# A change to a kernel

A Trainium2 kernel in Tile. Each change is traced through the code before it is run; then its result is given, and at the end why.

## The inputs

From the reference program:

~~~python
D_MODEL = 2048
BATCH = 1
SEQ = 256
DEPTH = 2
CHUNK = 64
EXPAND = 2
D_INNER = EXPAND * D_MODEL
HEAD_DIM = 128
N_HEADS = D_INNER // HEAD_DIM
N_LEFT_CHUNKS = 8
BAND = (N_LEFT_CHUNKS + 1) * CHUNK
REL_CLIP = 256
N_REL = 2 * REL_CLIP + 1
Q_BLOCK = 128
N_A_LAYERS = DEPTH // 2
N_B_LAYERS = DEPTH - N_A_LAYERS
EPS = 1e-6
NEG_INF = -1e30
kernel_name = "yoco_chunked_relbias_forgetting_attn"
_drawn_inputs = setup_inputs
def setup_inputs(seed: int = 0) -> dict:
    key = jax.random.key(seed)
    ks = jax.random.split(key, 16)
    f32 = jnp.float32
    d_scale = D_MODEL ** -0.5
    out_scale = 0.5 * D_INNER ** -0.5
    x = jax.random.normal(ks[0], (BATCH, SEQ, D_MODEL), f32)
    a_norm = 1.0 + 0.02 * jax.random.normal(ks[1], (N_A_LAYERS, D_MODEL), f32)
    a_w_in = d_scale * jax.random.normal(ks[2], (N_A_LAYERS, D_MODEL, 4 * D_INNER), f32)
    a_rel_bias = 0.1 * jax.random.normal(ks[3], (N_A_LAYERS, N_HEADS, N_REL), f32)
    a_w_out = out_scale * jax.random.normal(ks[4], (N_A_LAYERS, D_INNER, D_MODEL), f32)
    kv_norm = 1.0 + 0.02 * jax.random.normal(ks[5], (D_MODEL,), f32)
    kv_w = d_scale * jax.random.normal(ks[6], (D_MODEL, 2 * D_INNER), f32)
    f_w = d_scale * jax.random.normal(ks[7], (D_MODEL, N_HEADS), f32)
    f_b = jnp.linspace(1.0, 5.0, N_HEADS, dtype=f32) + 0.1 * jax.random.normal(ks[8], (N_HEADS,), f32)
    b_norm = 1.0 + 0.02 * jax.random.normal(ks[9], (N_B_LAYERS, D_MODEL), f32)
    b_w_in = d_scale * jax.random.normal(ks[10], (N_B_LAYERS, D_MODEL, 2 * D_INNER), f32)
    b_w_out = out_scale * jax.random.normal(ks[11], (N_B_LAYERS, D_INNER, D_MODEL), f32)
    final_norm = 1.0 + 0.02 * jax.random.normal(ks[12], (D_MODEL,), f32)
    return {"x": x, "a_norm": a_norm, "a_w_in": a_w_in, "a_rel_bias": a_rel_bias,
            "a_w_out": a_w_out, "kv_norm": kv_norm, "kv_w": kv_w, "f_w": f_w,
            "f_b": f_b, "b_norm": b_norm, "b_w_in": b_w_in, "b_w_out": b_w_out,
            "final_norm": final_norm}
def setup_inputs(seed=0):
    import zlib
    import numpy as np
    out = dict(_drawn_inputs(seed))
    spreads = {}
    factors = {'a_norm': 8.0,
     'a_rel_bias': 8.0,
     'kv_norm': 8.0,
     'f_w': 2.932,
     'b_norm': 8.0,
     'final_norm': 2.903}
    for name, (base, spread) in spreads.items():
        noise = np.random.default_rng([zlib.crc32(name.encode()), seed]).standard_normal(out[name].shape)
        drawn = base * np.exp(spread * noise) if base else spread * noise
        out[name] = __import__('jax').numpy.asarray(drawn.astype(out[name].dtype))
    for name, factor in factors.items():
        out[name] = (out[name] * factor).astype(out[name].dtype)
    return out
~~~

## The kernel

This version passes the check below.

~~~python
import numpy as np
from contextlib import ExitStack
import concourse.bass as bass
import concourse.tile as tile
from concourse import mybir
from concourse.masks import make_identity
from concourse._compat import with_exitstack
F32 = mybir.dt.float32
F32R = mybir.dt.float32r
AF = mybir.ActivationFunctionType
OP = mybir.AluOpType
AX = mybir.AxisListType
P = 128
S = 256
NT = S // P
D = 2048
DI = 4096
H = 32
DH = 128
CHUNK = 64
REL = 256
NREL = 2 * REL + 1
EPS = 1e-6
NEG = -1e30
SCALE = DH ** -0.5
KD = D // P
KI = DI // P
HG = 2
NG = H // HG
GC = HG * DH
UN = 512
KB = 2
SQ = 32
RAW = 5
DEPTH = 2
LATE = 8
KEPT = 5
BIG = 8
TERMS = 8
QK_STEPS = {0: 1, 1: 1, 2: 1, 3: 1, 4: 1, 5: 1, 6: 1, 7: 1}
PV_STEPS = {0: 2, 1: 2, 2: 1, 3: 1, 5: 1, 6: 1, 7: 1}
B1_STEPS = {0: 1, 1: 1, 2: 1, 3: 1, 4: 1, 5: 1, 6: 1, 7: 1}
B2_STEPS = {0: 2, 1: 1, 3: 1, 4: 1, 5: 1, 6: 1}
BO_STEPS = {i: 1 for i in range(16)}
def r32(ap):
    return ap.bitcast(F32)
@with_exitstack
def trunk(ctx, tc, x, a_norm, a_w_in, a_rel, a_w_out, kv_norm, kv_w, f_w, f_b,
          b_norm, b_w_in, b_w_out, final_norm, out):
    nc = tc.nc
    pe, act, dve, pool, sp = nc.tensor, nc.scalar, nc.vector, nc.gpsimd, nc.sync
    const = ctx.enter_context(tc.tile_pool(name="const", bufs=1))
    big = ctx.enter_context(tc.tile_pool(name="big", bufs=16))
    stream = ctx.enter_context(tc.tile_pool(name="stream", bufs=3))
    att = ctx.enter_context(tc.tile_pool(name="att", bufs=1))
    small = ctx.enter_context(tc.tile_pool(name="small", bufs=2))
    ps_acc = ctx.enter_context(tc.tile_pool(name="ps_acc", bufs=4, space=bass.MemoryType.PSUM))
    ps_at = ctx.enter_context(tc.tile_pool(name="ps_at", bufs=4, space=bass.MemoryType.PSUM))
    dram = ctx.enter_context(tc.tile_pool(name="dram", bufs=1, space=bass.MemoryType.DRAM))
    def bank(name):
        return ps_at.tile([P, 512], F32, name=name, tag="at")
    def big_tile(shape, dt, name):
        return big.tile(shape, dt, name=name, tag="big")
    xf = x.rearrange("b (t p) d -> p (b t) d", p=P)
    of = out.rearrange("b (t p) d -> p (b t) d", p=P)
    ident = const.tile([P, P], F32, name="ident")
    make_identity(nc, ident)
    gain = const.tile([P, 3 * KD], F32, name="gain")
    warm = const.tile([P, 1], F32, name="warm")
    pool.memset(warm, 0.0)
    act.activation(warm, warm, AF.Exp)
    def load_gains(norms, k0, eng):
        n = len(norms) * KD
        grow = small.tile([2 * KD, P], F32, name=f"grow{k0}", tag="grow", bufs=1)
        for i, g in enumerate(norms):
            eng.dma_start(out=grow[i * KD:(i + 1) * KD, :], in_=g.rearrange("(k p) -> k p", p=P))
        ps = bank(f"gain_ps{k0}")
        pe.transpose(ps[:, :n], grow[:n], ident[:n, :n])
        dve.tensor_copy(gain[:, k0:k0 + n], ps[:, :n])
    load_gains([a_norm], 0, act)
    GA, GKV, GB = 0, KD, 2 * KD
    triu = const.tile([P, P], F32, name="triu")
    pool.memset(triu, 1.0)
    pool.affine_select(out=triu, in_=triu, compare_op=OP.is_ge, fill=0.0, base=0,
                       pattern=[[1, P]], channel_multiplier=-1)
    ones = const.tile([P, P], F32, name="ones")
    pool.memset(ones, 1.0)
    def rstd_of(ssq, name, n=NT):
        v = small.tile([P, n], F32, name=f"v_{name}", tag="rs_v")
        dve.tensor_scalar(v, ssq, 1.0 / D, EPS, op0=OP.mult, op1=OP.add)
        sd = small.tile([P, n], F32, name=f"sd_{name}", tag="rs_sd")
        act.activation(sd, v, AF.Sqrt)
        y = small.tile([P, n], F32, name=f"y_{name}", tag="rs_y")
        dve.reciprocal(y, sd)
        r = const.tile([P, n], F32, name=f"rstd_{name}")
        e = small.tile([P, n], F32, name=f"e_{name}", tag="rs_e")
        dve.tensor_mul(e, y, y)
        dve.tensor_mul(e, e, v)
        dve.tensor_scalar(e, e, -0.5, 1.5, op0=OP.mult, op1=OP.add)
        dve.tensor_mul(r, y, e)
        if n < NT:
            return r, None
        hr = const.tile([P, n], F32, name=f"half_{name}")
        dve.tensor_scalar(hr, r, 0.5, None, op0=OP.mult)
        return r, hr
    class Stat:
        def __init__(self, name, n):
            self.hi = [big_tile([P, BIG, S], F32R, name=f"{name}h{i}") for i in range(n // BIG)]
            self.lo = [big_tile([P, BIG, S], F32R, name=f"{name}l{i}") for i in range(n // BIG)]
        def h(self, k):
            return self.hi[k // BIG][:, k % BIG, :]
        def l(self, k):
            return self.lo[k // BIG][:, k % BIG, :]
    def split_x(dst, src_ps, k, g0):
        hi, lo = dst.h(k), dst.l(k)
        gk = gain[:, g0 + k:g0 + k + 1]
        act.activation(hi, src_ps, AF.Copy, scale=gk)
        dve.scalar_tensor_tensor(lo, src_ps, gk, r32(hi), op0=OP.mult, op1=OP.subtract)
    def x_to_T(src, k0, outs):
        for c in range(0, 4, 2):
            ps = bank(f"xT_{k0 + c}")
            for i in range(2):
                for t in range(NT):
                    pe.transpose(ps[:, i * S + t * P:i * S + (t + 1) * P],
                                 src[t][:, (c + i) * P:(c + i + 1) * P], ident)
            for i in range(2):
                for dst, g0 in outs:
                    split_x(dst, ps[:, i * S:(i + 1) * S], k0 + c + i, g0)
    def mm3(acc, lhs, k, t, hi, lo, nk):
        ts = slice(t * P, (t + 1) * P)
        pe.matmul(acc[t], lhs.h(k)[:, ts], hi, start=k == 0, stop=False)
        pe.matmul(acc[t], lhs.h(k)[:, ts], lo, start=False, stop=False)
        pe.matmul(acc[t], lhs.l(k)[:, ts], hi, start=False, stop=k == nk - 1)
    class Feed:
        def __init__(self, specs):
            self.todo = ((spec, b) for spec in specs for b in range(spec["nk"] // KB))
            self.ready = []
            self.loads = []
        def load(self):
            for spec, b in self.todo:
                raw = stream.tile([P, KB, UN], F32, name=f"{spec['name']}_raw{b}", tag="raw", bufs=RAW)
                width = UN // len(spec["segs"])
                wr = spec["w"].rearrange("(k p) c -> p k c", p=P)
                for i, c in enumerate(spec["segs"]):
                    sp.dma_start(out=raw[:, :, i * width:(i + 1) * width],
                                 in_=wr[:, b * KB:(b + 1) * KB, c:c + width])
                self.loads.append((spec, b, raw))
                return
        def prepare(self):
            self.load()
            if not self.loads:
                return
            spec, b, raw = self.loads.pop(0)
            nm, h = spec["name"], b - (spec["nk"] // KB - spec["late"])
            if 0 <= h < spec["kept"]:
                both = big_tile([P, 2, KB, UN], F32R, f"{nm}_keep{b}")
                hi, lo = both[:, 0], both[:, 1]
            else:
                hi = stream.tile([P, KB, UN], F32R, name=f"{nm}_hi{b}", tag="hi")
                lo = stream.tile([P, KB, UN], F32R, name=f"{nm}_lo{b}", tag="lo")
            act.activation(hi, raw, AF.Copy)
            self.split = dve.tensor_sub(lo, raw, r32(hi))
            self.ready.append((hi, lo))
        def get(self):
            while len(self.ready) <= DEPTH:
                n = len(self.ready)
                self.prepare()
                if len(self.ready) == n:
                    break
            return self.ready.pop(0)
    def spec(name, w, segs, nk, late=0, kept=0):
        return dict(name=name, w=w, segs=segs, nk=nk, late=late, kept=kept)
    specs = []
    for g in range(NG):
        specs.append(spec(f"aqk{g}", a_w_in, [g * GC, DI + g * GC], KD))
        specs.append(spec(f"avg{g}", a_w_in, [2 * DI + g * GC, 3 * DI + g * GC], KD))
    for u in range(4):
        specs.append(spec(f"ao{u}", a_w_out, [u * UN], KI))
    for g in range(NG):
        specs.append(spec(f"bkv{g}", kv_w, [g * GC, DI + g * GC], KD))
        specs.append(spec(f"bqg{g}", b_w_in, [g * GC, DI + g * GC], KD))
    for u in range(4):
        last = u == 3
        specs.append(spec(f"bo{u}", b_w_out, [u * UN], KI, LATE if last else 0, KEPT if last else 0))
    feed = Feed(specs)
    order = iter(specs)
    def unit(lhs):
        sp_ = next(order)
        nk, nb = sp_["nk"], sp_["nk"] // KB
        acc = [ps_acc.tile([P, UN], F32, name=f"{sp_['name']}_acc{t}", tag="acc") for t in range(NT)]
        held = []
        for b in range(nb):
            hi, lo = feed.get()
            hold = b >= nb - sp_["late"]
            if hold:
                held.append((b, hi, lo))
            for j in range(KB):
                for t in range(1 if hold else NT):
                    mm3(acc, lhs, b * KB + j, t, hi[:, j], lo[:, j], nk)
            yield acc
        for b, hi, lo in held:
            for j in range(KB):
                mm3(acc, lhs, b * KB + j, 1, hi[:, j], lo[:, j], nk)
    def flip(dst, src, i):
        for j in range(P // SQ):
            dve.transpose(dst[j * SQ:(j + 1) * SQ, ..., i * SQ:(i + 1) * SQ],
                          src[i * SQ:(i + 1) * SQ, ..., j * SQ:(j + 1) * SQ])
    def evac_scaled(acc, c0, c1, rs, dst):
        for t in range(NT):
            act.activation(dst[:, t], acc[t][:, c0:c1], AF.Copy, scale=rs[:, t:t + 1])
    def split(src, tag):
        hi = att.tile(list(src.shape), F32R, name=f"{tag}h", tag=f"{tag}h")
        act.activation(hi, src, AF.Copy)
        lo = att.tile(list(src.shape), F32R, name=f"{tag}l", tag=f"{tag}l")
        dve.tensor_sub(lo, src, r32(hi))
        return hi, lo
    def dot3(out_, a, b, stop=True):
        pe.matmul(out_, a[0], b[0], start=True, stop=False)
        pe.matmul(out_, a[0], b[1], start=False, stop=False)
        pe.matmul(out_, a[1], b[0], start=False, stop=stop)
    def attention(g, bias1, bias0, qkT, vg, half, ocat):
        kh, kl = split(qkT[:, HG:], "wide")
        qh, ql = split(qkT[:, :HG, P:], "q1")
        yield
        s1p = bank("s1p")[:, :].rearrange("p (i s) -> p i s", i=HG)
        s0p = bank("s0p")[:, :HG * P].rearrange("p (i s) -> p i s", i=HG)
        for i in range(HG):
            dot3(s1p[:, i], (qh[:, i], ql[:, i]), (kh[:, i], kl[:, i]))
        for i in range(HG):
            pe.matmul(s0p[:, i], qkT[:, i, :P], qkT[:, HG + i, :P], start=True, stop=True)
        s = att.tile([P, HG, 1 + NT, P], F32, name="s", tag="s")
        sv = s.rearrange("p i c k -> p i (c k)")
        nm = small.tile([P, NT, HG], F32, name="nm")
        sm = small.tile([P, NT, HG], F32, name="sm")
        for t, sp_, s_, bias in ((1, s1p, sv[:, :, P:], bias1), (0, s0p, sv[:, :, :P], bias0)):
            dve.scalar_tensor_tensor(s_, sp_, SCALE, bias, op0=OP.mult, op1=OP.add)
            dve.tensor_reduce(nm[:, t], s_, axis=AX.X, op=OP.max, negate=True)
            for i in range(HG):
                act.activation(s_[:, i], s_[:, i], AF.Exp, bias=nm[:, t, i:i + 1],
                               accum_out=sm[:, t, i:i + 1])
            yield
        pT = att.tile([P, HG, 1 + NT, P], F32, name="pT")
        for b in range(P // SQ):
            flip(pT, s, b)
            yield
        ph, pl = split(pT[:, :, :NT].rearrange("p i c q -> p i (c q)"), "wide")
        c = small.tile([P, NT, HG], F32, name="csc")
        dve.reciprocal(c, sm)
        dve.tensor_mul(c, c, half[:, :, None].to_broadcast([P, NT, HG]))
        (vh, vl, v1), gs = vg()
        op = bank("op").rearrange("p (i s) -> p i s", i=HG)
        for i in range(HG):
            cols = slice(i * DH, (i + 1) * DH)
            dot3(op[:, i], (vh[:, cols], vl[:, cols]), (ph[:, i], pl[:, i]), False)
            pe.matmul(op[:, i, P:], v1[:, cols], pT[:, i, NT], start=False, stop=True)
        for t in range(NT):
            for i in range(HG):
                cols = slice(i * DH, (i + 1) * DH)
                act.activation(gs[:, t, cols], gs[:, t, cols], AF.Copy, scale=c[:, t, i:i + 1])
        yield
        gT = att.tile([P, HG, NT, P], F32, name="gT", tag="s")
        gsv, gTv = gs.rearrange("p t (i d) -> p t i d", d=DH), gT.rearrange("p i t q -> p t i q")
        for b in range(P // SQ):
            flip(gTv, gsv, b)
            if b % 2:
                yield
        oT = att.tile([P, HG, S], F32, name="oT", tag="pT")
        dve.tensor_mul(oT, op, gT.rearrange("p i t q -> p i (t q)"))
        h0 = g * HG
        hi = ocat.hi[h0 // BIG][:, h0 % BIG:h0 % BIG + HG, :]
        lo = ocat.lo[h0 // BIG][:, h0 % BIG:h0 % BIG + HG, :]
        act.activation(hi, oT, AF.Copy)
        dve.tensor_sub(lo, oT, r32(hi))
        yield
    def v_split(acc, c0, rs):
        hi = att.tile([P, GC], F32R, name="vh")
        lo = att.tile([P, GC], F32R, name="vl")
        v1 = att.tile([P, GC], F32, name="v1")
        src = acc[0][:, c0:c0 + GC]
        act.activation(hi, src, AF.Copy, scale=rs[:, 0:1])
        dve.scalar_tensor_tensor(lo, src, rs[:, 0:1], r32(hi), op0=OP.mult, op1=OP.subtract)
        act.activation(v1, acc[1][:, c0:c0 + GC], AF.Copy, scale=rs[:, 1:2])
        return hi, lo, v1
    def flip_rows(qkT, rows_, c0, c1):
        dst = qkT[:, c0:c1].rearrange("p c (t q) -> p t c q", t=NT)
        src = rows_.rearrange("p t (c d) -> p t c d", d=DH)[:, :, c0:c1]
        for b in range(P // SQ):
            flip(dst, src, b)
            yield
    def rows(n, name):
        return att.tile([P, NT, n], F32, name=name, tag=name)
    def heads(name):
        return att.tile([P, 2 * HG, S], F32, name=name, tag="qkT")
    def gate_from(acc, c0, half):
        gs = att.tile([P, NT, GC], F32, name="gs")
        for t in range(NT):
            th = gs[:, t]
            act.activation(th, acc[t][:, c0:c0 + GC], AF.Tanh, scale=half[:, t:t + 1])
            dve.scalar_tensor_tensor(gs[:, t], th, 1.0, acc[t][:, c0:c0 + GC], op0=OP.add, op1=OP.mult)
        return gs
    xT = Stat("xT", KD)
    xs = [big_tile([P, D], F32, name=f"x{t}") for t in range(NT)]
    ssq = const.tile([P, NT, 4], F32, name="ssq")
    def load_x(q):
        cs = slice(q * UN, (q + 1) * UN)
        for t in range(NT):
            sp.dma_start(out=xs[t][:, cs], in_=xf[:, t, cs])
        x_to_T([xs[t][:, cs] for t in range(NT)], q * 4, [(xT, GA)])
    def norm_a():
        junk = att.tile([P, UN], F32, name="junk", tag="s")
        for q in range(4):
            cs = slice(q * UN, (q + 1) * UN)
            for t in range(NT):
                dve.scalar_tensor_tensor(junk, xs[t][:, cs], 1.0, xs[t][:, cs],
                                         op0=OP.mult, op1=OP.mult, accum_out=ssq[:, t, q:q + 1])
        tot = const.tile([P, NT], F32, name="tot")
        dve.tensor_reduce(tot, ssq, axis=AX.X, op=OP.add)
        return rstd_of(tot, "a")
    def first():
        for q in range(1, 4):
            load_x(q)
            yield
            yield
    load_x(0)
    ahead = first()
    oA = Stat("oA", KI)
    side = None
    def side_a(g, accs):
        tb = att.tile([P, HG, S], F32, name="tb", tag="tb", bufs=2)
        for lo_, hi_, c0 in ((0, CHUNK, CHUNK), (CHUNK, P, 0)):
            pool.dma_start(out=tb[lo_:hi_, :, c0:], in_=bass.AP(
                tensor=a_rel.tensor, offset=a_rel.offset + g * HG * NREL + REL + 1 - P + lo_ + c0,
                ap=[[1, hi_ - lo_], [NREL, HG], [1, S - c0]]))
        pool.memset(tb[:CHUNK, :, :CHUNK], NEG)
        bias1 = tb[:, :, ::-1]
        bias0 = tb[:, :, P - 1::-1]
        qk = rows(UN, "qk")
        evac_scaled(accs["qk"], 0, UN, rsA, qk)
        yield
        qkT = heads("qkT")
        yield from flip_rows(qkT, qk, 0, 2 * HG)
        def vg():
            return accs["v"], accs["g"]
        yield from attention(g, bias1, bias0, qkT, vg, halfA, oA)
    def close_vg(accs):
        accs["v"] = v_split(accs["vg"], 0, rsA)
        accs["g"] = gate_from(accs["vg"], GC, halfA)
    def advance(side, n=1):
        if side is not None:
            for _ in range(n):
                next(side, None)
    def drive(gen, side, steps):
        acc = None
        for i, acc in enumerate(gen):
            advance(side, steps.get(i, 0))
        return acc
    def finish(side):
        advance(side, 99)
    prev = None
    for g in range(NG):
        accs = {}
        accs["qk"] = drive(unit(xT),
                           prev if g else ahead, PV_STEPS if g else {i: 1 for i in range(8)})
        if g == 0:
            load_gains([kv_norm, b_norm], KD, pool)
            rsA, halfA = norm_a()
        finish(prev)
        prev = side_a(g, accs)
        advance(prev)
        accs["vg"] = drive(unit(xT), prev, QK_STEPS)
        close_vg(accs)
    x1d = dram.tile([P, NT, D], F32, name="x1d")
    ssq1 = const.tile([P, NT, 4], F32, name="ssq1")
    xkv = Stat("xkv", KD)
    xb = Stat("xb", KD)
    def x1_to_T(xin, u):
        xinT = heads("xinT")
        for _ in flip_rows(xinT, xin, 0, 2 * HG):
            yield
        for i in range(4):
            for dst, g0 in ((xkv, GKV), (xb, GB)):
                split_x(dst, xinT[:, i], u * 4 + i, g0)
            yield
    for u in range(4):
        cs = slice(u * UN, (u + 1) * UN)
        xin = rows(UN, "qk")
        for t in range(NT):
            pool.dma_start(out=xin[:, t], in_=xf[:, t, cs])
        acc = drive(unit(oA), prev, BO_STEPS if u else PV_STEPS)
        finish(prev)
        prev = None
        for t in range(NT):
            dve.tensor_add(xin[:, t], acc[t], xin[:, t])
            pool.dma_start(out=x1d[:, t, cs], in_=xin[:, t])
        if u < 3:
            prev = x1_to_T(xin, u)
        else:
            x_to_T([xin[:, t] for t in range(NT)], u * 4, [(xkv, GKV), (xb, GB)])
        for t in range(NT):
            act.activation(att.tile([P, UN], F32, name="junk", tag="s"), xin[:, t], AF.Square, accum_out=ssq1[:, t, u:u + 1])
    tot1 = const.tile([P, NT], F32, name="tot1")
    dve.tensor_reduce(tot1, ssq1, axis=AX.X, op=OP.add)
    rsB, halfB = rstd_of(tot1, "b")
    fw = att.tile([P, KD, H], F32, name="fw", tag="s")
    pool.dma_start(out=fw, in_=f_w.rearrange("(k p) h -> p k h", p=P))
    fwh = att.tile([P, KD, H], F32R, name="fwh", tag="wideh")
    fwl = att.tile([P, KD, H], F32R, name="fwl", tag="widel")
    act.activation(fwh, fw, AF.Copy)
    dve.tensor_sub(fwl, fw, r32(fwh))
    fb = const.tile([P, H], F32, name="fb")
    pool.dma_start(out=fb, in_=bass.AP(tensor=f_b.tensor, offset=f_b.offset, ap=[[0, P], [1, H]]))
    cum = const.tile([P, NT, H], F32, name="cum")
    cumd = dram.tile([H, S], F32, name="cumd")
    def forget():
        zp = bank("zp")[:H, :S]
        for k in range(KD):
            pe.matmul(zp, fwh[:, k], xkv.h(k), start=k == 0, stop=False)
            pe.matmul(zp, fwl[:, k], xkv.h(k), start=False, stop=False)
            pe.matmul(zp, fwh[:, k], xkv.l(k), start=False, stop=k == KD - 1)
        zT = const.tile([H, S], F32, name="cTs")
        act.activation(zT, zp, AF.Copy)
        yield
        ps = bank("fps")
        for t in range(NT):
            pe.transpose(ps[:, t * H:(t + 1) * H], zT[:, t * P:(t + 1) * P], ident[:H, :H])
        n = NT * H
        wt = att.tile([P, 6, n], F32, name="f_work", tag="s")
        w = {nm: wt[:, i] for i, nm in enumerate(("z", "a", "e", "s", "s2", "q"))}
        w["l"] = const.tile([P, n], F32, name="f_l")
        for t in range(NT):
            dve.scalar_tensor_tensor(w["z"][:, t * H:(t + 1) * H], ps[:, t * H:(t + 1) * H],
                                     rsB[:, t:t + 1], fb, op0=OP.mult, op1=OP.add)
        dve.scalar_tensor_tensor(w["a"], w["z"], -1.0, w["z"], op0=OP.mult, op1=OP.max)
        act.activation(w["e"], w["a"], AF.Exp, scale=-1.0)
        dve.tensor_scalar(w["s2"], w["e"], 2.0, None, op0=OP.add)
        dve.reciprocal(w["s"], w["s2"])
        dve.tensor_mul(w["s"], w["s"], w["e"])
        dve.tensor_mul(w["s2"], w["s"], w["s"])
        dve.tensor_scalar(w["q"], w["s2"], 1.0 / (2 * TERMS + 1), None, op0=OP.mult)
        for i in range(TERMS - 1, 0, -1):
            dve.scalar_tensor_tensor(w["q"], w["q"], 1.0 / (2 * i + 1), w["s2"], op0=OP.add, op1=OP.mult)
        dve.scalar_tensor_tensor(w["q"], w["q"], 1.0, w["s"], op0=OP.add, op1=OP.mult)
        dve.tensor_scalar(w["a"], w["z"], 0.0, None, op0=OP.min)
        dve.scalar_tensor_tensor(w["l"], w["q"], -2.0, w["a"], op0=OP.mult, op1=OP.add)
        yield
        cp = bank("cp")
        for t in range(NT):
            for c in range(t + 1):
                pe.matmul(cp[:, t * H:(t + 1) * H], triu if c == t else ones, w["l"][:, c * H:(c + 1) * H],
                          start=c == 0, stop=c == t)
        dve.tensor_copy(cum, cp[:, :n].rearrange("p (t h) -> p t h", t=NT))
        yield
        cT = bank("cT")
        for t in range(NT):
            pe.transpose(cT[:H, t * P:(t + 1) * P], cum[:, t], ident)
        dve.tensor_copy(zT, cT[:H, :S])
        pool.dma_start(out=cumd, in_=zT)
        yield
    oB = Stat("oB", KI)
    def side_b(g, accs):
        cb = att.tile([P, HG, S], F32, name="cb", tag="tb", bufs=2)
        pool.dma_start(out=cb, in_=bass.AP(tensor=cumd.tensor, offset=cumd.offset + g * HG * S,
                                           ap=[[0, P], [S, HG], [1, S]]))
        d0 = att.tile([P, HG, P], F32, name="d0")
        for i in range(HG):
            h = g * HG + i
            act.activation(d0[:, i], cb[:, i, :P], AF.Identity, bias=cum[:, 0, h:h + 1], scale=-1.0)
            act.activation(cb[:, i], cb[:, i], AF.Identity, bias=cum[:, 1, h:h + 1], scale=-1.0)
        for ap in (cb[:, :, P:], d0):
            pool.affine_select(out=ap, in_=ap, compare_op=OP.is_ge, fill=NEG, base=0,
                               pattern=[[0, HG], [-1, P]], channel_multiplier=1)
        qk = rows(UN, "qk")
        evac_scaled(accs["kv"], 0, GC, rsB, qk[:, :, GC:])
        v = v_split(accs["kv"], GC, rsB)
        yield
        qkT = heads("qkT")
        yield from flip_rows(qkT, qk, HG, 2 * HG)
        evac_scaled(accs["qg"], 0, GC, rsB, qk[:, :, :GC])
        gs = gate_from(accs["qg"], GC, halfB)
        yield
        yield from flip_rows(qkT, qk, 0, HG)
        yield from attention(g, cb, d0, qkT, lambda: (v, gs), halfB, oB)
    prev = None
    fg = forget()
    for g in range(NG):
        accs = {}
        accs["kv"] = drive(unit(xkv), prev, B1_STEPS)
        accs["qg"] = drive(unit(xb),
                           prev if g else fg, B2_STEPS if g else {1: 1, 2: 1, 4: 1, 6: 1})
        finish(prev)
        prev = side_b(g, accs)
        advance(prev, 6)
    gfin = big_tile([P, D], F32, name="gfin")
    pool.dma_start(out=gfin, in_=bass.AP(tensor=final_norm.tensor, offset=final_norm.offset, ap=[[0, P], [1, D]]))
    ssq2 = const.tile([P, NT, 4], F32, name="ssq2")
    xg = [big_tile([P, D], F32, name=f"xg{t}") for t in range(NT)]
    def residual(acc, xin, u, t):
        cs = slice(u * UN, (u + 1) * UN)
        dve.tensor_add(xin[:, t], acc[t], xin[:, t])
        act.activation(att.tile([P, UN], F32, name="junk", tag="s"), xin[:, t], AF.Square,
                       accum_out=ssq2[:, t, u:u + 1])
        dve.tensor_mul(xg[t][:, cs], xin[:, t], gfin[:, cs])
    def finish_tile(t):
        tot = const.tile([P, 1], F32, name=f"tot2_{t}")
        dve.tensor_reduce(tot, ssq2[:, t], axis=AX.X, op=OP.add)
        rs, _ = rstd_of(tot, f"f{t}", 1)
        for u in range(4):
            cs = slice(u * UN, (u + 1) * UN)
            if u % 2:
                act.activation(xg[t][:, cs], xg[t][:, cs], AF.Copy, scale=rs)
            else:
                dve.tensor_scalar(xg[t][:, cs], xg[t][:, cs], rs, None, op0=OP.mult)
            sp.dma_start(out=of[:, t, cs], in_=xg[t][:, cs])
    for u in range(4):
        xin = rows(UN, "qk")
        pool.dma_start(out=xin, in_=x1d[:, :, u * UN:(u + 1) * UN])
        last = u == 3
        acc = drive(unit(oB), prev, BO_STEPS)
        finish(prev)
        prev = None
        for t in range(NT):
            residual(acc, xin, u, t)
            if last:
                finish_tile(t)
_INS = ["x", "a_norm", "a_w_in", "a_rel_bias", "a_w_out", "kv_norm", "kv_w", "f_w", "f_b",
        "b_norm", "b_w_in", "b_w_out", "final_norm"]
_LAYER = {"a_norm", "a_w_in", "a_rel_bias", "a_w_out", "b_norm", "b_w_in", "b_w_out"}
def kernel(**inputs):
    import concourse.bacc as bacc
    from concourse.bass_utils import run_bass_kernel_spmd
    nc = bacc.Bacc("TRN2", target_bir_lowering=False, num_devices=1)
    arrays, args = {}, []
    for name in _INS:
        a = np.ascontiguousarray(inputs[name])
        if name in _LAYER:
            a = a.reshape(a.shape[1:])
        arrays[f"in_{name}"] = a
        args.append(nc.dram_tensor(f"in_{name}", a.shape, mybir.dt.from_np(a.dtype), kind="ExternalInput").ap())
    o = nc.dram_tensor("out_0", (1, S, D), F32, kind="ExternalOutput").ap()
    with tile.TileContext(nc) as tc:
        trunk(tc, *args, o)
    r = run_bass_kernel_spmd(nc, [arrays], core_ids=[0])
    return r.results[0]["out_0"]
~~~

## The check

Each version is built for the chip and then run in the instruction-level simulator with its race detector on. The run must end, and the outputs must be finite and agree with the reference within bounds. A version can fail by a data race, a semaphore race, a deadlock, NaN or inf, wrong values, a read of memory that it has not written, or a refusal by the build. The simulator fills memory that was never written with NaN and refuses most reads of bytes that still belong to an earlier tile. Tile gives a tile its slot at its first write; tiles of one tag take their slots in the order in which the code first writes them, while other ready work may be reordered; a deadlock over slots is found when the kernel is built. The race detector takes semaphore waits and drains, with what follows from them, as order. Queue order serves between TensorE's matmuls and transposes, except in the row-tile case below; on another engine it does not order a compute instruction's write after an earlier compute instruction's read, whatever the distance. It also counts as data races, when nothing orders them, two engines on one PSUM bank and 32-partition quadrant, reads included; two matmuls from different row tiles of one tiling mode into one bank and quadrant; and two Pool instructions in which different Q7 cores both read or both write the same 16 partitions, the cores being counted from each operand's start partition. A wait on an engine's compute instruction covers its earlier compute instructions. Most reads of SBUF or PSUM bytes last written under another tensor's name are refused, padding included.

## Change 1, to the kernel above

~~~diff
--- before.py
+++ after.py
@@ -38,7 +38,7 @@
 BIG = 8
 TERMS = 8
 QK_STEPS = {0: 1, 1: 1, 2: 1, 3: 1, 4: 1, 5: 1, 6: 1, 7: 1}
-PV_STEPS = {0: 2, 1: 2, 2: 1, 3: 1, 5: 1, 6: 1, 7: 1}
+PV_STEPS = {0: 2, 1: 2, 2: 1, 3: 1, 4: 1, 5: 1, 6: 1, 7: 1}
 B1_STEPS = {0: 1, 1: 1, 2: 1, 3: 1, 4: 1, 5: 1, 6: 1, 7: 1}
 B2_STEPS = {0: 2, 1: 1, 3: 1, 4: 1, 5: 1, 6: 1}
 BO_STEPS = {i: 1 for i in range(16)}
@@ -76,8 +76,8 @@
             eng.dma_start(out=grow[i * KD:(i + 1) * KD, :], in_=g.rearrange("(k p) -> k p", p=P))
         ps = bank(f"gain_ps{k0}")
         pe.transpose(ps[:, :n], grow[:n], ident[:n, :n])
-        dve.tensor_copy(gain[:, k0:k0 + n], ps[:, :n])
-    load_gains([a_norm], 0, act)
+        return dve.tensor_copy(gain[:, k0:k0 + n], ps[:, :n])
+    gain_a = load_gains([a_norm], 0, act)
     GA, GKV, GB = 0, KD, 2 * KD
     triu = const.tile([P, P], F32, name="triu")
     pool.memset(triu, 1.0)
@@ -136,6 +136,7 @@
             self.todo = ((spec, b) for spec in specs for b in range(spec["nk"] // KB))
             self.ready = []
             self.loads = []
+            self.splits = []
         def load(self):
             for spec, b in self.todo:
                 raw = stream.tile([P, KB, UN], F32, name=f"{spec['name']}_raw{b}", tag="raw", bufs=RAW)
@@ -159,14 +160,16 @@
                 hi = stream.tile([P, KB, UN], F32R, name=f"{nm}_hi{b}", tag="hi")
                 lo = stream.tile([P, KB, UN], F32R, name=f"{nm}_lo{b}", tag="lo")
             act.activation(hi, raw, AF.Copy)
-            self.split = dve.tensor_sub(lo, raw, r32(hi))
+            self.splits.append(dve.tensor_sub(lo, raw, r32(hi)))
             self.ready.append((hi, lo))
-        def get(self):
+        def fill(self):
             while len(self.ready) <= DEPTH:
                 n = len(self.ready)
                 self.prepare()
                 if len(self.ready) == n:
                     break
+        def get(self):
+            self.fill()
             return self.ready.pop(0)
     def spec(name, w, segs, nk, late=0, kept=0):
         return dict(name=name, w=w, segs=segs, nk=nk, late=late, kept=kept)
@@ -247,6 +250,7 @@
         c = small.tile([P, NT, HG], F32, name="csc")
         dve.reciprocal(c, sm)
         dve.tensor_mul(c, c, half[:, :, None].to_broadcast([P, NT, HG]))
+        yield
         (vh, vl, v1), gs = vg()
         op = bank("op").rearrange("p (i s) -> p i s", i=HG)
         for i in range(HG):
@@ -321,7 +325,9 @@
             load_x(q)
             yield
             yield
-    load_x(0)
+    with tc.issue_after(gain_a.ins):
+        load_x(0)
+        feed.fill()
     ahead = first()
     oA = Stat("oA", KI)
     side = None
@@ -363,7 +369,8 @@
                            prev if g else ahead, PV_STEPS if g else {i: 1 for i in range(8)})
         if g == 0:
             load_gains([kv_norm, b_norm], KD, pool)
-            rsA, halfA = norm_a()
+            with tc.issue_after(feed.splits[4].ins):
+                rsA, halfA = norm_a()
         finish(prev)
         prev = side_a(g, accs)
         advance(prev)
~~~

### Trace

1. The diff, hunk by hunk.
 - `PV_STEPS` gains `4: 1`. It is used in phase A's qk drives for g>0 and in output unit `ao0`.
 - `load_gains` returns its DVE copy, bound to `gain_a`.
 - `Feed` gets a `splits` list. `prepare` appends each `tensor_sub` to it.
 - `get` is divided into `fill` and `pop`. Tags raw, hi and lo are touched through `prepare`, whose tile calls are unchanged.
 - `attention` gets a `yield` between the `csc` products and `vg()`. Both `side_a` and `side_b` use this generator.
 - `load_x(0)` and a new `feed.fill()` run under `issue_after(gain_a.ins)`.
 - `norm_a()` runs under `issue_after(feed.splits[4].ins)`.

2. Early fill. `while len(self.ready) <= DEPTH` with DEPTH=2 makes three blocks, so three raw, three hi and three lo tiles (raw has 5 slots, hi and lo have 3). The first `get` then finds 3 ready, prepares nothing and pops b0. The second `get` finds 2 ready and prepares b3. Its hi tile takes b0's slot, and b0's matmuls are already traced by then. The sequence of first writes per tag is the one the old `get` gave, so the early fill adds no slot wait. This closes at `return self.ready.pop(0)`.

3. Does the edge to `gain_a` close a cycle? The edge applies to instructions on `gain_a`'s engine, DVE: the `split_x` subtractions and three weight splits. `gain_a` depends on the `grow` DMA, `ident` and one transpose. None of these needs x or a weight block. The `split_x` calls read `gain` in any case. The edges point one way, so there is no cycle.

4. Does `splits[4]` exist, and can it wait on `norm_a`? Unit `aqk0` has nk=16, so nb=8 gets. The fill makes 3 splits and gets two to eight make 7 more, so 10 exist when the drive ends. Index 4 is block b4. It waits on its raw DMA and on the hi/lo slots released by b1's matmuls, which need xT k=2,3 from `load_x(0)`. Nothing there needs `rsA` or `ssq`, so the edge is acyclic. `norm_a`'s junk tile uses tag s before any attention does. This closes.

5. Phase A with the extra yield. Counting resumptions of `side_a`: 1 is the evacuation, 2-5 are flips, 6 is the splits, 7 and 8 are the scores, 9-12 are the pT flips. Resumption 13 is now only `ph, pl` and `c`. Resumption 14 is `vg()` and `op`, 15 and 16 are the gT flips, and 17 writes `ocat`.
 `advance(prev)` does 1, and `QK_STEPS` does 2-9. `close_vg` then fills `accs["v"]`, so `vg()` at 14 finds its keys.
 In the next drive, i=0 does 10,11; i=1 does 12,13; i=2 does 14; i=3 does 15; i=4 does 16; i=5 does 17.

6. Phase A into `ao0`. Group 15 writes oA heads 30,31 at resumption 17, after i=5. `unit(oA)` has nk=32, nb=16, and reads k=30,31 in b=15. The write is traced ten blocks before that read. The added `4: 1` compensates for the yield, and this side closes.

7. Phase B, middle groups. Counting resumptions of `side_b`: 1 is cb, d0, the kv evacuation and v; 2-5 are the k flips; 6 is the q evacuation and gate; 7-10 are the q flips; 11 is the splits; 12 and 13 are the scores; 14-17 are the pT flips; 18 is now `ph, pl` and `c`; 19 is `op`; 20 and 21 are the gT flips; 22 is `oT` and the two writes to oB. Before the change the oB writes were at 21.
 `advance(prev, 6)` does 1-6, `B1_STEPS` (8 steps) does 7-14, and `B2_STEPS` (2+1+1+1+1+1=7) does 15-21. The write is now left to `finish(prev)`, which runs before the next `side_b`. The units of these drives read xkv and xb, not oB, so groups 0-14 stay correct.

8. Phase B, last group: who writes oB heads 30,31 before `unit(oB)` reads them? After g=15 `prev` has had 6 resumptions. Then `acc = drive(unit(oB), prev, BO_STEPS)` runs, with `BO_STEPS` one per i for i=0..15. In `drive`, `advance` runs after the unit has yielded i, and the unit issues block b's matmuls before that yield. So i gives resumption 7+i: i=0 gives 7, i=7 gives 14, i=14 gives 21, i=15 gives 22.

9. At block b=15, `mm3(acc, lhs, b * KB + j, ...)` takes k=30 and k=31, and `lhs.h(30)` is `oB.hi[3][:, 6, :]`. Those matmuls are traced after resumption 21 and before resumption 22. The lines that fill these bytes, `act.activation(hi, oT, AF.Copy)` and `dve.tensor_sub(lo, oT, r32(hi))` with h0=30, are in resumption 22. Before the change resumption 21, at i=14, wrote them just ahead of b=15, with no step to spare. `BO_STEPS` did not change.

10. Could scheduling still put the write first? Dependencies come from the traced order, so the later ACT and DVE writes are a write after the matmuls' read and wait for it. Could `late` defer the block? `bo0` has late=0, so `hold` is false and the reads happen in the loop. `finish(prev)` comes after the drive.

11. What do the matmuls find? `oB.hi[3]` has heads 24-29 written by groups 12-14, so its slot is granted and no slot deadlock arises from this read. Indices 6 and 7 of that tile have no writer under its name. The tag big has 16 slots of 8 KiB (8·256·4 bytes): xT takes 4 tiles, x 2, oA 8, xkv 4, xb 4 and oB 8, so oB reuses slots of earlier tiles. Those bytes belong to an earlier tile, or else were never written. The check refuses the former read; in the latter case the bytes hold the NaN fill.

12. Other items. Across the added yield `ph`, `pl` and `c` stay live while only unit matmuls and the feed's loads and splits are traced. No other writer of tags wideh, widel or csc comes between. PSUM bank `op` is now first written one step later, with four slots in tag at and no conflicting holder. No race is found.

13. Weighing. The early fill, both `issue_after` blocks and the phase A stepping hold. The extra yield moves the last oB write past the last block of `unit(oB)` in `bo0`, on every schedule, since it is fixed by trace order. The forecast is a refused read of bytes of `oB.hi[3]` that its owner has not written.

Verdict before the run: it reads memory that it has not written, or goes out of bounds (chance of passing: 3 in 100).

### Result

The version read memory that it had not written, or went out of bounds.

~~~text
RuntimeError: Attempt to read data for sbuf tensor oBh3_8485 (id: 1361) accessed memory that's potentially conflicting with
  - oAh3_148 (line 63, id: 31)
~~~

## Trying a fix

Steps 8, 9 and 11 found this fault: oBh3_8485 (id 1361) is `oB.hi[3]`, read at block 15 before resumption 22 writes heads 30 and 31, so its bytes still belong to oAh3_148 (id 31, line 63). One extra early resumption in that drive supplies the missing step.

~~~diff
--- before.py
+++ after.py
@@ -523,5 +523,5 @@
         pool.dma_start(out=xin, in_=x1d[:, :, u * UN:(u + 1) * UN])
         last = u == 3
-        acc = drive(unit(oB), prev, BO_STEPS)
+        acc = drive(unit(oB), prev, {**BO_STEPS, 0: 2})
         finish(prev)
         prev = None
~~~

Step i=0 now gives resumptions 7 and 8, so i=14 gives resumption 22. Both oB writes are then traced before block 15, where the unchanged kernel had them. For u above 0 `prev` is None, so the added step does nothing there. No tile or slot is added, and phase A keeps its counts. The remaining risk is a race later in the run that the refused read hid. Chance of passing: 93 in 100.

The patched version passed the check.

The run confirms that resumption 22, brought forward to i=14, ends the refused read; the patched version was not run on a chip. The patch cures the fault and keeps every line of the change. It leaves no step to spare before block 15. Groups 0 to 14 still leave their last oB write to `finish(prev)`, which needs no mending, since no phase-B unit before `bo0` reads oB. The early fill and both `issue_after` blocks passed only together with the rest.

## Why change 1 failed

The deciding rule, that most reads of bytes last written under another name are refused, is the check's. Before the change the last oB write was resumption 21, and the advance after i=14 made it just ahead of block 15, so the traced order gave those matmuls a write to wait for. The message gives no index, but heads 24 to 29 of that tile are written earlier in the traced order, and the patch, which only brings the resumptions of this drive forward, ends the refusal: the bytes are those of heads 30 and 31.

On a chip (not run) the traced order puts the matmuls first, so `bo0` would multiply stale data into the output: wrong values.

The trace in hindsight. Steps 8 and 9 decided it: the resumption counts 6, 21 and 22, and the matmuls of k=30 and 31 ahead of the last advance, recount correctly. Step 11 left open whether the bytes were an earlier tile's or never written; the message settles that as an earlier tile's. The message does not test steps 2 to 4, but the patched version keeps those lines and passed the check. Step 7's middle groups also recount: 6 + 8 + 7 is 21, leaving 22 to `finish(prev)`, and the patched version passes with that unchanged.

To carry over. When a yield is added to a generator advanced by a fixed step table, recount which resumption makes its last write and compare it with the first read of those bytes in the traced order, above all for the last group, whose consumer is the driving unit itself.
